# A change to a kernel

A Trainium2 kernel in raw Bass. Each change is traced through the code before it is run; then its result is given, and at the end why.

## The inputs

From the reference program:

~~~python
D_MODEL = 2048
BATCH = 1
SEQ = 256
DEPTH = 2
N_A = DEPTH // 2
N_B = DEPTH - N_A
A_QK_DIM = 128
A_V_DIM = 2 * A_QK_DIM
A_HEADS = D_MODEL // A_V_DIM
A_WIDTH = A_HEADS * A_V_DIM
B_HEAD_DIM = 128
B_HEADS = D_MODEL // B_HEAD_DIM
B_WIDTH = B_HEADS * B_HEAD_DIM
BLOCK = 128
NEG = -1e30
EPS = 1e-5
DN_ALPHA = (2.0 * DEPTH) ** 0.25
DN_BETA = (8.0 * DEPTH) ** -0.25
DEPTH_2 = 1
GRID_W = 64
CTX_LEN = 256
N_MIXERS = 2
S5_GROUP = 16
S5_GROUPS = D_MODEL // S5_GROUP
S5_STATE = 64
S5_DT_MIN = 0.001
S5_DT_MAX = 0.1
HG_HEADS = 16
HG_DK = D_MODEL // HG_HEADS
HG_DV = D_MODEL // HG_HEADS
HG_CHUNK = 32
MLP_HIDDEN = 4 * D_MODEL
NORM_EPS = 1e-6
_drawn_inputs = setup_inputs
def setup_inputs(seed=0):
    out = dict(first_inputs(seed))
    for name, value in second_inputs(seed + 1).items():
        if name != "x":
            out[name + "_2"] = value
    return out
def setup_inputs(seed=0):
    import zlib
    import numpy as np
    out = dict(_drawn_inputs(seed))
    spreads = {}
    factors = {'b_mod': 5.731,
     'a_lam_q1': 7.892,
     'a_lam_k1': 8.0,
     'a_lam_q2': 8.0,
     'a_lam_k2': 6.597,
     'a_subln_g': 25.873,
     'kv_b_mod': 8.0,
     'ctx_2': 83.456,
     'c_ctx_2': 158.848,
     'norm_mix_pre_2': 3.799,
     'norm_mix_post_2': 4.011,
     'norm_mlp_pre_2': 3.584,
     'norm_mlp_post_2': 4.133,
     's5_a_re_2': 200.0,
     's5_a_im_2': 3.732,
     's5_log_dt_2': 4.764,
     's5_b_re_2': 4.348,
     's5_b_im_2': 4.294,
     's5_c_re_2': 4.315,
     's5_c_im_2': 4.269}
    for name, (base, spread) in spreads.items():
        noise = np.random.default_rng([zlib.crc32(name.encode()), seed]).standard_normal(out[name].shape)
        drawn = base * np.exp(spread * noise) if base else spread * noise
        out[name] = __import__('jax').numpy.asarray(drawn.astype(out[name].dtype))
    for name, factor in factors.items():
        out[name] = (out[name] * factor).astype(out[name].dtype)
    return out
~~~

## The kernel

This version passes the check below. Parts that the changes do not touch are left out, as marked.

~~~python
import math
from contextlib import ExitStack
import concourse.bass as bass
from concourse import mybir
F32 = mybir.dt.float32
F32R = mybir.dt.float32r
ALU = mybir.AluOpType
ACT = mybir.ActivationFunctionType
AX = mybir.AxisListType.X
MUL, ADD, SUB, MAX, MIN = ALU.mult, ALU.add, ALU.subtract, ALU.max, ALU.min
D = 2048
KT = 16
# ... lines 13 to 19 left out
GA, GD, GC, GM, GV = (0, 1, 2), (0, 1, 2, 3), (5, 6), (4,), (0, 1, 2, 3, 5, 6)
GL, GT, GO = (0, 1), (2, 3), (2, 3, 5, 6)
class Turns:
    def __init__(self):
        self.at, self.turn, self.had = {}, {}, {}
    def use(self, key, group, dmas=1):
        k = self.turn.get(group, 0)
        self.turn[group] = k + 1
        place = group[k % len(group)]
        self.had[place] = self.had.get(place, 0) + dmas
        self.at[key] = (place, self.had[place])
class Order:
    def __init__(self, sems):
        self.sems, self.n, self.own = sems, {}, None
    def up(self, name):
        self.n[name] = self.n.get(name, 0) + 1
        self.own = (self.sems[name], self.n[name])
        return self.sems[name], 1
# ... lines 38 to 42 left out
MOD_END = {g: max(j for j, (h, _) in enumerate(MODS) if h == g) for g, _ in MODS}
MOD_FIRST = {g: min(j for j, (h, _) in enumerate(MODS) if h == g) for g, _ in MODS}
# ... lines 45 to 59 left out
FRONT = [(kind, 0, p) for kind in ("wout0", "q", "g", "k", "v", "wout1") for p in range(4)]
GLU = [(kind, 0, p) for p in range(4) for kind in ("value", "gate")]
MLP = [(kind, g, p) for g in range(4) for kind in ("in", "out") for p in range(4)]
STEPS = FRONT + GLU + MLP
# ... lines 64 to 69 stand in the diff
def tiles_by(part):
    return TILES_B + -(-(16 * N_PRE - TILES_B) * part // 96)
KK_AFTER = [min(16 * N_PRE, tiles_by(6 * (ch + 1)) + 2) for ch in range(16)]
def mod_done(group):
    return MOD_GROUPS.index(group) + 1
def tables():
    ring, bank = Turns(), Turns()
    slots = tuple(range(NSLOT))
    def load(*key):
        for q in range(4):
            ring.use((*key, q), slots)
    def mod(j):
        load("mod", j)
        bank.use(("mod", j), GM)
    def step(n):
        for q in range(4):
            if (n, q) in DVE_PART:
                ring.use(("mod", *DVE_PART[n, q]), slots)
            ring.use(("step", n, q), slots)
        for b in range(2):
            bank.use(("step", n, b), GD)
    def tile(i):
        pn, k = divmod(i, 16)
        if k == 0:
            for b in range(2):
                bank.use(("proj", pn, b), GD if pn < N_PRE else GL)
        if k % 4 == 0:
            ring.use(("proj", pn, k // 4), slots)
    for i in range(3):
        bank.use(("cols", i), GA)
# ... lines 100 to 144 left out
    for layer in range(2):
# ... lines 146 to 150 left out
        for n in (range(0, N_W1), range(N_W1, N_GLU))[layer]:
# ... lines 152 to 154 left out
            if n == N_K:
                bank.use(("zf",), GC)
# ... lines 157 to 164 left out
        for n in ("nFT", "FN"):
            bank.use((n,), GA)
        for t in range(35):
            if 0 <= t - 3 < 32:
                bank.use(("fo", t - 3), GC)
            if 0 <= t - 2 < 32:
                bank.use(("ft", t - 2), GT)
            if t < 32:
                bank.use(("fs", t), GL)
            if t in MOD_AT_B:
                mod(MOD_AT_B[t])
    bank.use(("ss", 1), GC)
    for pc in range(8):
        bank.use(("u", 1, pc), GC)
    for f in range(2):
        for i in range(8):
            ring.use(("ms", f, i), slots)
            bank.use(("vl", f, i), GV)
    for f in range(2):
        for i in range(4):
            for i2 in (i, i + 4):
                ring.use(("cl", f, i2), slots, 2)
            bank.use(("y", f, i), GD)
        for k in range(4 * f, 4 * f + 4):
# ... lines 189 to 197 stand in the diff
    return ring, bank
def build(nc, A, out):
    ctx = ExitStack()
    with ctx:
        ring_t, bank_t = tables()
        names = ["rows", "x", "ctx", "hc", "kk", "lam", "sub", "b", "c", "ar", "ai", "dt", "ms0", "ms1", "cl0", "cl1", "toep", "out", "bcg", "bcb",
                 "zf", "x_out", "x_back", "te0", "te1", "te2", "te3", "st0", "st1", "st2", "p0", "p1", "p2", "p3", "x1",
                 "dve", "act", "pool",
                 "ident", "cin", "cexp", "cact", "dtexp", "lam_cols", "scol", "mod_sum", "mod_bias", "Bbar", "taken", "half",
# ... lines 207 to 213 stand in the diff
        EMPTIED = [ctx.enter_context(nc.semaphore(f"bank{i}_emptied")) for i in range(7)]
        def landed(*key):
            i, n = ring_t.at[key]
            return LANDED[i], 16 * n
# ... lines 218 to 220 left out
        def emptied(*key):
            i, n = bank_t.at[key]
            return EMPTIED[i], n
        def fill(*key):
            return FILLED[bank_t.at[key][0]], 1
        def bank(*key):
            return banks[bank_t.at[key][0]]
        sb = lambda name, n: ctx.enter_context(nc.sbuf_tensor(name, [128, n], F32))
# ... lines 229 to 233 left out
        sm = sb("sm", 16 * 128)
        ident = sb("ident", 128)
# ... lines 236 to 238 left out
        st = sb("st", 256)
# ... lines 240 to 267 left out
        kk_d = nc.dram_tensor("corners", [128, 3840], F32).ap()
# ... lines 269 to 296 left out
        for name, src, n in vecs:
# ... lines 298 to 376 left out
        xv = tok2(0)
# ... lines 378 to 413 left out
        tz = sm[:, 1088:1120].rearrange("p (t h) -> p t h", t=2)
        zz = sm[:, 1120:1152].rearrange("p (t h) -> p t h", t=2)
        nFT = sm[:, 1408:1664]
        FN = sm[:, 1664:1696].rearrange("p (t h) -> p t h", t=2)
# ... lines 418 to 441 left out
        PHk, PLk, x_raw = DLk, HHk, kmaj(R3)
        PW, PG = HL[:, 1152:1152 + 512 * NT], WHI[:, 0:512 * NG]
        yN = y_mlp[:, :].rearrange("p (t n) -> p t n", t=2)
        aN = N1[:, :].rearrange("p (t n) -> p t n", t=2)
# ... lines 446 to 455 stand in the diff
            return [bank("step", n, b)[:, :] for b in range(2)]
        def whi(h):
            return (AW if h < 8 * N_GLU else WHI)[:, 1024 * (h % 4):1024 * (h % 4) + 1024].rearrange("p (k n) -> p k n", k=2)
        def raw_half(h):
# ... lines 460 to 478 left out
        part_no = {key: i + 1 for i, key in enumerate(part_of)}
        def spent(key):
            kind = key[0]
            if kind == "ms":
                return filled("vl", key[1], key[2])
            if kind == "cl":
                return filled("y", key[1], key[2] % 4)
            if kind == "step":
# ... lines 487 to 492 left out
        def sync_program(sp):
            order = list(ring_t.at)
            held = {}
            def place(*key):
                i = ring_t.at[key][0]
                if i in held:
                    sp.wait_ge(*spent(held[i]))
# ... lines 500 to 502 left out
            def load(key, W, k0, n0, q):
                dst, sem = place(*key, q)
                src = W[k0 + 512 * q:k0 + 512 * q + 512, n0:n0 + 512].rearrange("(k p) n -> p k n", p=128)
                sp.dma_start(dst.rearrange("p (k n) -> p k n", k=4), src).then_inc(sem, 16)
# ... lines 507 to 517 left out
            for dst, src in row_copies:
                sp.dma_start(dst, src).then_inc(S["rows"], 16)
# ... lines 520 to 531 left out
            sp.wait_ge(S["st0"], 16 * 6)
            sp.wait_ge(S["st1"], 16 * 5)
            sp.wait_ge(S["st2"], 16 * 5)
            sp.wait_ge(*filled("proj", 15, 1))
            sp.dma_start(reg(24576, 4096), proj_d[0]).then_inc(S["p0"], 16)
            sp.dma_start(reg(12288, 4096), proj_d[1]).then_inc(S["p1"], 16)
            sp.wait_ge(S["st0"], 16 * 8)
            sp.wait_ge(S["st1"], 16 * 8)
            sp.wait_ge(S["st2"], 16 * 8)
            sp.wait_ge(*filled("bl", 31, 1))
            sp.dma_start(reg(8192, 4096), proj_d[2]).then_inc(S["p2"], 16)
            sp.wait_ge(S["st0"], 16 * 11)
            sp.wait_ge(S["st1"], 16 * 11)
            sp.wait_ge(S["st2"], 16 * 10)
            sp.wait_ge(S["blm"], 32)
            sp.dma_start(reg(4096, 4096), proj_d[3]).then_inc(S["p3"], 16)
# ... lines 548 to 552 left out
            def step(n):
                kind, g, p = STEPS[n]
# ... lines 555 to 570 left out
            for n in range(N_W1, N_GLU):
                step(n)
                if n == N_W1:
                    sp.wait_ge(*filled("fo", 31))
                    sp.wait_ge(S["x_out"], 16)
                    sp.dma_start(reg(0, 4096), x_d).then_inc(S["x_back"], 16)
            sp.wait_ge(S["ms0"], 16 * 16)
            sp.wait_ge(S["ms1"], 16 * 16)
            def toep(f, i):
                e, g0 = toep_at(i), 8 * (8 * f + i)
                sp.dma_start(toep_rows(e), toep_d[:, 128 * g0:128 * g0 + 2048]).then_inc(S[f"te{e}"], 16)
            def cl(f, i):
                for i2 in (i, i + 4):
                    dst, sem = place("cl", f, i2)
                    c0 = 1024 * (8 * f + i2)
                    sp.dma_start(dst[:, 0:1024], cl_d[:, c0:c0 + 1024]).then_inc(sem, 16)
                    sp.dma_start(dst[:, 1024:2048], cl_d[:, 16384 + c0:16384 + c0 + 1024]).then_inc(sem, 16)
            sp.wait_ge(S["cl0"], 16 * 16)
            sp.wait_ge(S["cl1"], 16 * 16)
            sp.wait_ge(S["toep"], 16 * 64)
            sp.wait_ge(S["hc"], 16 * 8)
            for f in range(2):
                for i in range(8):
                    dst, sem = place("ms", f, i)
                    d0 = 64 * (i // 4) + 32 * f + 8 * (i % 4)
                    sp.dma_start(dst, m_state_d[:, d0 * 256:d0 * 256 + 2048]).then_inc(sem, 16)
# ... lines 597 to 601 left out
            sp.wait_ge(S["step"], 31)
# ... lines 603 to 605 left out
            sp.wait_ge(*filled("y", 0, 1))
# ... lines 607 to 610 left out
            sp.wait_ge(*filled("y", 0, 3))
            toep(1, 2)
            toep(1, 6)
            cl(1, 2)
            cl(1, 3)
# ... lines 616 to 625 stand in the diff
            def by_pair(dst, src, name):
                n = dst.shape[1] // 2
                for d_ in range(2):
                    for g2 in range(2):
                        g.dma_start(dst[64 * d_:64 * d_ + 64, n * g2:n * g2 + n],
                                    src[d_, 64 * g2:64 * g2 + 64]).then_inc(S[name], 16)
# ... lines 632 to 635 left out
            g.memset(ident[:, :], 0.0).then_inc(*o.up("pool"))
            g.wait_ge(*o.own)
            g.affine_select(out=ident[:, :], in_=ident[:, :], compare_op=ALU.not_equal, fill=1.0, base=0,
                            pattern=[[-1, 128]], channel_multiplier=1).then_inc(*o.up("ident"))
# ... lines 640 to 647 left out
            for r_, nm in enumerate(("re", "im")):
                by_pair(reg(R1 + 2048 * r_, 2048), A[f"s5_b_{nm}_2"][0].rearrange("d g p h -> d g (p h)"), "b")
            for r_, nm in enumerate(("re", "im")):
# ... lines 651 to 654 left out
            for i, n in enumerate(("a_lam_q1", "a_lam_k1", "a_lam_q2", "a_lam_k2")):
# ... lines 656 to 710 left out
            def norm_rows(l):
                g.dma_start(lnB, A["ln_b"][l:l + 1, :].to_broadcast([128, 2048])).then_inc(S["bcb"], 16)
                g.wait_ge(*filled("oT", l, 7))
                if l == 0:
                    g.dma_start(xv, A["x"][0].rearrange("(t p) n -> p t n", p=128)).then_inc(S["x1"], 16)
# ... lines 716 to 722 left out
            for q in range(8):
                g.wait_ge(*filled("step", N_Q + 4 + q, 1))
                for b in range(8):
                    dst = toep_d[16 * q:16 * q + 16].rearrange("h (a b x) -> b h a x", b=8, x=128)[b]
                    src = kk_d[16 * b:16 * b + 16].rearrange("h (a y) -> h a y", a=16)[:, :, 16 * (7 - q):16 * (7 - q) + 128]
                    g.dma_start(dst, src).then_inc(S["toep"], 16)
            g.wait_ge(*filled("fo", 31))
            norm_rows(1)
            for t2 in range(2):
                g.wait_ge(S["ln"], 3 + t2)
                for a_ in range(4):
                    p0 = 32 * a_ + 16 * t2
                    g.dma_start(HC[p0:p0 + 16], xv[:, t2, 512 * a_:512 * a_ + 512]).then_inc(S["hc"], 16)
        def scalar_program(a):
            o = Order(S)
            def act(dst, src, f, *to, **kw):
                return a.activation(dst, src, f, **kw).then_inc(*(to or o.up("act")))
            def copy(dst, src, *to):
                return a.copy(dst, src).then_inc(*(to or o.up("act")))
# ... lines 742 to 744 left out
            def own():
                a.wait_ge(*o.own)
            def rsqrt(dst, var, tmp, r):
                a.wait_ge(S["var"], r + 1)
                act(tmp, var, ACT.Ln)
                own()
                act(dst, tmp, ACT.Exp, *o.up("rs0"), scale=-0.5)
            def turned_in(which, dst, acol_, bcol_, n_scol):
                for k2 in range(1, 8, 2):
                    a.wait_ge(*filled("xt", which, k2))
                    if k2 == 1:
                        a.wait_ge(S["scol"], n_scol)
                    for j in range(2):
                        k = 2 * k2 + j
                        act(dst[:, k, :], bank("xt", which, k2)[:, 256 * j:256 * j + 256], ACT.Identity,
                            *(empty("xt", which, k2) if j else o.up("act")), scale=acol_[:, k:k + 1], bias=bcol_[:, k:k + 1])
                    yield k2
            def bcast(which, dst, *part):
                for q in part or range(4):
                    a.wait_ge(*filled("bc", which, q))
                    copy(dst[:, 512 * q:512 * q + 512], bank("bc", which, q)[:, :], *empty("bc", which, q))
            def to_T(layer):
                for k2 in range(8):
                    a.wait_ge(*filled("oT", layer, k2))
                    if layer == 0:
                        a.wait_ge(S["on"], min(2 * k2 + 2, 8))
                    copy(AHk[:, 2 * k2:2 * k2 + 2, :], bank("oT", layer, k2)[:, :].rearrange("p (j n) -> p j n", j=2), *o.up("oth"))
            def in_hi(dst, src, q):
                copy(quarter(dst, q), quarter(src, q), *o.up("hhi"))
            def w_hi(h):
                if h >= 8 * NS:
# ... lines 776 to 781 left out
            def round_of(n, last=False):
                for h in range(8 * n + 4, 8 * n + (8 if last else 12)):
                    if h == 8 * n + 11:
                        finish(n)
# ... lines 786 to 791 stand in the diff
                bs_ = step_banks(n)
                if kind == "q":
                    for j, b in enumerate(bs_):
                        k = 4 * p + 2 * j
                        a.wait_ge(*filled("step", n, j))
                        a.mul(qT[1][:, k:k + 2, :], b.rearrange("p (j n) -> p j n", j=2), QK_SCALE).then_inc(*empty("step", n, j))
                elif kind == "g":
                    for j, b in enumerate(bs_):
# ... lines 800 to 803 left out
                elif kind == "k":
                    for j, b in enumerate(bs_):
# ... lines 806 to 808 left out
                elif kind == "v":
                    if p == 0:
                        a.wait_ge(S["x_out"], 16)
                    for j, b in enumerate(bs_):
                        a.wait_ge(*filled("step", n, j))
                        copy(vN[1][:, j, cs], b, *empty("step", n, j))
                elif kind == "value":
                    for j, b in enumerate(bs_):
                        a.wait_ge(*filled("step", n, j))
                        if n == N_GLU and j == 0:
                            a.wait_ge(S["hlo"], 4 * OPERAND[N_GLU] + 4)
                        copy(aN[:, j, cs], b, *empty("step", n, j))
                elif kind == "gate":
                    for j, b in enumerate(bs_):
                        a.wait_ge(*filled("step", n, j))
                        if p:
                            a.wait_ge(S["gated"], 2 * p - 1 + j)
                        act(exs[j], b, ACT.Sigmoid, *empty("step", n, j))
                elif kind == "out" and gr == 0:
# ... lines 828 to 833 stand in the diff
                        a.wait_ge(*filled("step", n, j))
                        if i:
                            a.wait_ge(S["hid"], i + j - 1)
                        act(SQ[:, 512 * j:512 * j + 512], b, ACT.Relu, *empty("step", n, j))
# ... lines 838 to 855 left out
            def split_in(which, raw_, acol_, bcol_, n_scol, dst, first=8 * NS):
                for k2 in turned_in(which, raw_, acol_, bcol_, n_scol):
                    if k2 > 1:
                        a.wait_ge(*emptied("xt", which, k2 - 3))
                        own()
                        in_hi(dst, raw_, k2 // 2 - 1)
                        w_hi(first + k2 // 2 - 1)
                a.wait_ge(*emptied("xt", which, 6))
# ... lines 864 to 915 left out
            def turn(run):
                a.wait_ge(S["rstd"], run + 1)
                for q in range(1, 8, 2):
                    src, dst = row_of(run, q)
# ... lines 920 to 968 left out
            for t in range(21):
                if 0 <= t - 5 < 16:
# ... lines 971 to 976 left out
                    act(MSB[:, 1792:2048], b[:, 0:256], ACT.Square, *empty("ao", i), scale=r0,
                        accum_out=ssq_a[:, 2 * h + t2:2 * h + t2 + 1])
                if 0 <= t - 1 < 16:
# ... lines 980 to 982 left out
                    for c in range(2):
                        act(p[:, c, :], p[:, c, :], ACT.Exp, *o.up("aexp" if c else "act"), bias=s_[:, c:c + 1],
                            accum_out=s_[:, 2 + c:3 + c])
# ... lines 986 to 1039 left out
            def v_step(f, i):
                d_, sl, hf = i // 4, i // 2 % 2, i % 2
# ... lines 1042 to 1061 left out
            def squares(p):
                for j in range(2):
                    a.wait_ge(S["gated"], 2 * p + j + 1)
                    own()
                    act(SQ[:, 0:512], aN[:, j, 512 * p:512 * p + 512], ACT.Square, *o.up("gsq"),
                        accum_out=ssq_g[:, 4 * j + p:4 * j + p + 1])
            a.wait_ge(*filled("z", 7))
            a.wait_ge(S["step"], 62)
            for h in range(8 * N_GLU, 8 * N_GLU + 4):
                w_hi(h)
            for t in range(6):
# ... lines 1073 to 1078 left out
                    in_hi(HHk, zT, q)
                if t < 4:
                    if t == 0:
                        a.wait_ge(*emptied("z", 6))
                    own()
# ... lines 1084 to 1113 stand in the diff
                return v.tensor_tensor(dst, x, y, op).then_inc(*(to or o.up("dve")))
            def ts(dst, x, s1, s2, o1, o2, *to):
                if s2 is None:
                    return v.tensor_scalar(dst, x, s1, None, o1).then_inc(*(to or o.up("dve")))
                return v.tensor_scalar(dst, x, s1, s2, o1, o2).then_inc(*(to or o.up("dve")))
            def stt(dst, x, s1, y, o1, o2, *to):
                return v.scalar_tensor_tensor(out=dst, in0=x, scalar=s1, in1=y, op0=o1, op1=o2
                                              ).then_inc(*(to or o.up("dve")))
            def copy(dst, src, *to):
                return v.tensor_copy(dst, src).then_inc(*(to or o.up("dve")))
            def recip(dst, src, *to):
                return v.reciprocal(dst, src).then_inc(*(to or o.up("dve")))
# ... lines 1126 to 1128 left out
            def own():
                v.wait_ge(*o.own)
            def newton(dst, var, tmp, r, *to):
                v.wait_ge(S["rs0"], r + 1)
                tt(tmp, dst, dst, MUL)
                own()
                tt(tmp, tmp, var, MUL)
                own()
                ts(tmp, tmp, -0.5, 1.5, MUL, ADD)
                own()
                tt(dst, dst, tmp, MUL, *to)
            def turned_in(which, dst, acol_, bcol_):
                for k2 in range(0, 8, 2):
                    v.wait_ge(*filled("xt", which, k2))
                    if k2 == 0:
# ... lines 1144 to 1148 left out
                    yield k2
            def to_T(layer, *part):
                for k2 in part or range(8):
                    v.wait_ge(S["oth"], 8 * layer + k2 + 1)
                    tt(ALk[:, 2 * k2:2 * k2 + 2, :], bank("oT", layer, k2)[:, :].rearrange("p (j n) -> p j n", j=2),
                       AHk[:, 2 * k2:2 * k2 + 2, :], SUB, *empty("oT", layer, k2))
            def w_lo(h):
                if h >= 8 * NS:
# ... lines 1157 to 1159 left out
            def in_lo(dst, hi_, src, q, n):
                v.wait_ge(S["hhi"], 4 * OPERAND[n] + q + 1)
                own()
                tt(quarter(dst, q), quarter(src, q), quarter(hi_, q), SUB, *o.up("hlo"))
            def split_in(which, raw_, acol_, bcol_, hi_, dst, n, first=8 * NS):
                for k2 in turned_in(which, raw_, acol_, bcol_):
                    if k2:
                        v.wait_ge(*emptied("xt", which, k2 - 1))
                        in_lo(dst, hi_, raw_, k2 // 2 - 1, n)
                        w_lo(first + k2 // 2 - 1)
                v.wait_ge(*emptied("xt", which, 7))
                in_lo(dst, hi_, raw_, 3, n)
                w_lo(first + 3)
            def round_of(n, last=False):
                for h in range(8 * n + 4, 8 * n + (8 if last else 12)):
                    if h == 8 * n + 11:
                        finish(n)
                    w_lo(h)
                    if n < 8 and h % 2:
                        scan_ctx(1)
                    if n - n % 2 in DVE_MOD.values():
# ... lines 1181 to 1186 stand in the diff
                c_k, w_k = cwide[:, k, mod_c(j)], chunk("mod", j, k // 4)[:, k % 4, :]
                if k == 0 and j - 2 in DVE_MOD:
                    v.wait_ge(S["mod_sum"], j - 1)
                if k % 4 == 0:
                    v.wait_ge(*landed("mod", j, k // 4))
                own()
                to = o.up("dtaken" if k % 4 == 3 else "dve")
                if k == 0:
                    ts(mod_acc(j), w_k, c_k, None, MUL, None, *to)
                else:
                    stt(mod_acc(j), w_k, c_k, mod_acc(j), MUL, ADD, *to)
            def finish(n):
                kind, gr, p = STEPS[n]
                cs = slice(512 * p, 512 * p + 512)
                bs_ = step_banks(n)
                if kind in ("wout0", "wout1"):
                    for j, b in enumerate(bs_):
                        v.wait_ge(*filled("step", n, j))
                        own()
                        tt(res_tmp, b, bcA[:, cs], MUL, *empty("step", n, j))
                        own()
                        stt(xv[:, j, cs], xv[:, j, cs], ALPHA, res_tmp, MUL, ADD)
                        own()
                        v.bn_stats(bs[:, j, p, :], xv[:, j, cs]).then_inc(*o.up("dve"))
                elif kind == "g":
                    for j, b in enumerate(bs_):
                        v.wait_ge(S["gsil"], 2 * p + j + 1)
                        tt(gN[1][:, j, cs], b, exb[j], MUL, *empty("step", n, j))
                elif kind == "gate":
                    for j in range(2):
# ... lines 1217 to 1222 stand in the diff
                        if gr == 1:
# ... lines 1224 to 1229 stand in the diff
                        sq = SQ[:, 512 * j:512 * j + 512]
                        v.wait_ge(*emptied("step", n, j))
                        tt(sq, sq, sq, MUL, *o.up("relu2"))
                    for j in range(2):
# ... lines 1234 to 1436 left out
            v.wait_ge(S["ident"], 1)
            v.tensor_reduce(mask16[:, 0:16], ident[:, :].rearrange("p (b h) -> p h b", b=8), AX, ADD).then_inc(*o.up("dve"))
# ... lines 1439 to 1441 left out
            def cmul(xr, xi, Lv, nd, T, d0, outr, outi, tmp, neg, name):
                o4 = lambda y: y.rearrange("p (d t h) -> p d t h", d=nd, t=T)
                X = lambda x: x[:, d0:d0 + nd, :].unsqueeze(2).to_broadcast([128, nd, T, 16])
# ... lines 1445 to 1489 left out
            v.reduce_sum(ls[:, 0:1], lamv[:, 0:128], AX).then_inc(*o.up("dve"))
            v.reduce_sum(ls[:, 1:2], lamv[:, 256:384], AX).then_inc(*o.up("lamx"))
# ... lines 1492 to 1511 left out
            def turn(run):
                v.wait_ge(S["rstd"], run + 1)
                for q in range(0, 8, 2):
                    src, dst = row_of(run, q)
# ... lines 1516 to 1588 left out
            for t in range(21):
# ... lines 1590 to 1606 left out
                if 0 <= t - 1 < 16:
# ... lines 1608 to 1621 left out
                    v.tensor_reduce(s_[:, 0:2], p, AX, MAX, negate=True).then_inc(*o.up("amax"))
# ... lines 1623 to 1638 left out
            def layer_norm(l):
# ... lines 1640 to 1648 left out
                for t2 in range(2):
                    for op, sc_, row in ((SUB, mv[:, t2, 0:1], lnG), (MUL, st[:, 6 + t2:7 + t2], lnB)):
                        own()
                        for hf in range(2):
                            cs = slice(1024 * hf, 1024 * hf + 1024)
# ... lines 1654 to 1656 left out
            v.wait_ge(*emptied("bc", "m0g", 3))
            for n in range(N_W1):
# ... lines 1659 to 1666 left out
                elif n == N_K:
                    v.wait_ge(*emptied("xt", "q", 7))
# ... lines 1669 to 1693 left out
            for t in range(35):
                if 0 <= t - 3 < 32:
# ... lines 1696 to 1698 left out
                    cs = slice(128 * h, 128 * h + 128)
# ... lines 1700 to 1704 left out
                if 0 <= t - 1 < 32:
# ... lines 1706 to 1715 left out
                    v.tensor_reduce(s_[:, 0:1], p, AX, MAX, negate=True).then_inc(*o.up("fmax"))
# ... lines 1717 to 1719 left out
            v.tensor_reduce(of_row, ident[:, :].rearrange("p (c q) -> p q c", q=8), AX, ADD).then_inc(*o.up("dve"))
            v.memset(sm[:, 1168:1424], 0.0).then_inc(*o.up("dve"))
# ... lines 1722 to 1726 left out
            v.wait_ge(*emptied("bc", "m1g", 3))
# ... lines 1728 to 1731 left out
            v.memset(ones, 1.0).then_inc(*o.up("ones"))
# ... lines 1733 to 1762 left out
            for h in range(8 * N_GLU, 8 * N_GLU + 4):
                w_lo(h)
            for t in range(6):
                if 0 <= t - 2 < 4:
# ... lines 1767 to 1771 left out
                    in_lo(HLk, HHk, zT, q, N_GLU)
                if t < 4:
                    z, e_ = reg(4096 + 1024 * t, 1024), reg(8192 + 1024 * t, 1024)
                    v.wait_ge(S["gq"], t + 1)
                    ts(e_, e_, 0.044715, 1.0, MUL, ADD)
                    own()
                    tt(e_, e_, z, MUL, *o.up("gx"))
            mod_bias("m2b")
            own()
# ... lines 1781 to 1813 stand in the diff
                if n == max(DVE_MOD.values()) + 3:
# ... lines 1815 to 1829 stand in the diff
            def tr(dst, src, k=128):
                return p.transpose(dst, src, ident[0:k, 0:k])
            said = {}
            def room(*key):
                i = bank_t.at[key][0]
                if i in said:
                    p.wait_ge(*emptied(*said[i]))
                said[i] = key
            def sums(j):
                group, nt = MODS[j]
                if j in DVE_MOD:
                    p.wait_ge(S["dtaken"], 4 * list(DVE_MOD).index(j) + 4)
                    p.wait_ge(S["ones"], 1)
# ... lines 1843 to 1848 left out
                for i in range(4):
                    c0 = 256 + 2 * (nt + i) if group == "m2a" else mod_base(j) + i
                    rows, by = (mod_acc(j), ones) if j in DVE_MOD else (ROWS, sel[:, c_])
                    t = mm(MB0[:, c0:c0 + c_.stop - c_.start], rows[:, 128 * i:128 * i + 128], by, True, True)
                t.then_inc(S["mod_sum"], 1)
            def mod(j):
                if j and j - 1 not in [MOD_END[g_] for g_ in SUMMED]:
                    sums(j - 1)
                for q in range(4):
                    w = chunk("mod", j, q)
                    p.wait_ge(*landed("mod", j, q))
                    if q == 0:
                        room("mod", j)
# ... lines 1862 to 1867 stand in the diff
                    room(*key)
                    for j in range(2):
                        for t2 in range(2):
                            k = 2 * k2 + j
                            t = tr(bank(*key)[:, 256 * j + 128 * t2:256 * j + 128 * t2 + 128],
                                   src[:, t2, 128 * k:128 * k + 128])
                    t.then_inc(*fill(*key))
            def to_T(layer, *part):
                for k2 in part or range(8):
                    key = ("oT", layer, k2)
                    if layer == 0:
                        p.wait_ge(S["on"], k2 + 1)
                    room(*key)
                    for j in range(2):
                        for t2 in range(2):
                            k = 2 * k2 + j
                            t = tr(bank(*key)[:, 256 * j + 128 * t2:256 * j + 128 * t2 + 128],
                                   oN[layer][:, t2, 128 * k:128 * k + 128])
                    t.then_inc(*fill(*key))
            def bcast(which, colap, *part):
                for q in part or range(4):
                    room("bc", which, q)
                    for j in range(4):
                        k = 4 * q + j
                        t = mm(bank("bc", which, q)[:, 128 * j:128 * j + 128],
                               colap[:, k:k + 1].to_broadcast([128, 128]), ident[:, :], True, True)
                    t.then_inc(*fill("bc", which, q))
            def multiply(n):
                kind, gr, pn = STEPS[n]
                a_hi, a_lo = (AHk, ALk) if n < N_GLU else (DHk, DLk) if kind == "out" else (HHk, HLk)
                for j in range(2):
                    room("step", n, j)
                for r in range(8):
# ... lines 1901 to 1904 left out
                    if kind == "out" and r % 2 == 0:
                        p.wait_ge(S["hid"], 8 * gr + r + 2)
# ... lines 1907 to 1913 left out
                    if kind in TURNED:
                        for cb in range(4):
# ... lines 1916 to 1921 left out
                            if r == 7 and cb % 2:
                                t.then_inc(*fill("step", n, cb // 2))
                    else:
                        for j in range(2):
# ... lines 1926 to 1930 left out
                            if r == 7:
                                t.then_inc(*fill("step", n, j))
                    if r < 7:
                        t.then_inc(S["half"], 1)
            def pre_tile(i):
# ... lines 1936 to 1943 left out
                for b in range(2):
# ... lines 1945 to 1954 left out
                    if k == 15:
                        t.then_inc(*fill("proj", pn, b))
                if k < 15:
                    t.then_inc(S["tile"], 1)
            p.wait_ge(S["ident"], 1)
            p.wait_ge(S["rows"], 16 * len(row_copies))
            for i in range(3):
                m = min(128, ncol - 128 * i)
                room("cols", i)
                tr(bank("cols", i)[:, 0:m], reg(128 * i, 128)[0:m, :], k=m).then_inc(*fill("cols", i))
            p.wait_ge(S["cact"], 2)
            for j in range(8):
# ... lines 1967 to 1970 left out
                if j == 4:
# ... lines 1972 to 1975 left out
                    t.then_inc(*fill("lam"))
            sums(MOD_END["m0s"])
            turn_in(0, x0, range(6, 8))
            def state(i):
# ... lines 1980 to 1983 left out
                for j in range(4):
                    h = 4 * h4 + j
                    for g2 in range(2):
                        src = craw[:, r_, g2, h, :] if i >= 8 else braw[:, r_, g2, :, h]
                        t = mm(bank("st", w, i % 8)[64 * g2:64 * g2 + 64, 128 * j:128 * j + 128], src, ident[:, :], True, True)
                t.then_inc(*fill("st", w, i % 8))
            def corners(ch):
# ... lines 1991 to 2000 left out
                t.then_inc(*fill("kk", ch))
# ... lines 2002 to 2012 left out
            def u_turn(run, pc):
# ... lines 2014 to 2022 left out
                t.then_inc(*fill("u", run, pc))
            def u_sums(run):
                room("ss", run)
                if run == 0:
                    p.wait_ge(S["sq"], 1)
                    p.wait_ge(S["sq_even"], 1)
                    mm(bank("ss", 0)[:, 0:8], sel[:, :], ssu, True, True).then_inc(*fill("ss", 0))
                else:
# ... lines 2031 to 2034 left out
                    t.then_inc(*fill("ss", 1))
# ... lines 2036 to 2040 left out
            t.then_inc(*fill("fu"))
# ... lines 2042 to 2048 left out
            def v_chunk(key, mv, Uv, d0):
# ... lines 2050 to 2058 left out
                t.then_inc(*fill(*key))
            for b in range(33):
                if b < 32:
                    p.wait_ge(S["blm"], b + 1)
                    for r in range(2):
# ... lines 2064 to 2066 left out
                        t.then_inc(*fill("bl", b, r))
# ... lines 2068 to 2078 left out
            for t_ in range(21):
                if 0 <= t_ - 5 < 16:
# ... lines 2081 to 2089 left out
                    t.then_inc(*fill("ao", i))
                if 0 <= t_ - 4 < 16:
# ... lines 2092 to 2096 left out
                    t.then_inc(*fill("at", i))
                if t_ < 16:
# ... lines 2099 to 2104 left out
                    t.then_inc(*fill("as", t_))
# ... lines 2106 to 2109 left out
            for n in range(N_W1):
# ... lines 2111 to 2115 left out
                elif n == N_K:
                    turn_in("k", xv)
                    p.wait_ge(S["zf"], 32)
                    p.wait_ge(*emptied("xt", "k", 6))
                    p.wait_ge(*emptied("xt", "k", 7))
# ... lines 2121 to 2125 left out
                    t.then_inc(*fill("zf"))
# ... lines 2127 to 2133 left out
            t.then_inc(*fill("nFT"))
# ... lines 2135 to 2138 left out
            t.then_inc(*fill("FN"))
            p.wait_ge(*emptied("FN"))
            for t_ in range(35):
                if 0 <= t_ - 3 < 32:
# ... lines 2143 to 2149 left out
                    t.then_inc(*fill("fo", i))
                if 0 <= t_ - 2 < 32:
# ... lines 2152 to 2156 left out
                    t.then_inc(*fill("ft", i))
                if t_ < 32:
# ... lines 2159 to 2165 left out
                    mm(b[:, 0:w_], ident[0:16, h:h + 1].to_broadcast([16, 128]), nFT[0:16, 0:w_], False, True
                       ).then_inc(*fill("fs", t_))
# ... lines 2168 to 2184 left out
            for f in range(2):
                p.wait_ge(S["step"], 31 * (f + 1))
                for i in range(4):
# ... lines 2188 to 2197 left out
                    room("y", f, i)
                    for j in range(4):
                        out_ = [b[32 * n:32 * n + 32, 128 * j:128 * j + 128] for n in range(4)]
                        for d_ in range(2):
                            for r_ in range(2):
                                for n, (i2, g2) in enumerate(four):
                                    h2 = slice(64 * g2, 64 * g2 + 64)
                                    s_ = Hs[h2, f, 32 * d_:32 * d_ + 32, r_, 4 * i2 + j]
                                    mm(out_[n], s_, cl[i2][h2, d_, j, r_, :], d_ == 0 and r_ == 0, False)
                        for n, (i2, g2) in enumerate(four):
                            t = mm(out_[n], UL[:, 32 * f + 4 * i2 + j + 64 * g2, :], wt[i2][:, 2 * (4 * g4 + j) + g2, :], False, True)
                    t.then_inc(*fill("y", f, i))
                for i in (2, 3):
                    p.wait_ge(*emptied("y", f, i))
                for k in range(4 * f, 4 * f + 4):
                    room("z", k)
                    for q in range(4):
                        t = tr(bank("z", k)[:, 128 * q:128 * q + 128], Y[:, k // 2, 4 * (k % 2) + q, :, :].rearrange("p g h -> p (g h)"))
                    t.then_inc(*fill("z", k))
            for n in range(N_GLU, N_MLP):
# ... lines 2218 to 2234 stand in the diff
        @block.sync
        def _(e):
            sync_program(e)
        @block.gpsimd
# ... lines 2239 to 2254 left out
def kernel(**inputs):
# ... lines 2256 to 2260 left out
    for name in _INS:
        a = _np.ascontiguousarray(inputs[name])
        arrays[f"in_{name}"] = a
        args[name] = nc.dram_tensor(f"in_{name}", a.shape, mybir.dt.from_np(a.dtype), kind="ExternalInput").ap()
    out = nc.dram_tensor("out_0", (1, 256, 2048), F32, kind="ExternalOutput").ap()
# ... lines 2266 to 2268 left out
~~~

## The check

Each version is built for the chip and then run in the instruction-level simulator with its race detector on. The run must end, and the outputs must be finite and agree with the reference within bounds. A version can fail by a data race, a semaphore race, a deadlock, NaN or inf, wrong values, a read of memory that it has not written, or a refusal by the build. The simulator fills memory that was never written with NaN and refuses most reads of bytes that still belong to an earlier tile. The race detector takes semaphore waits and drains, with what follows from them, as order. Queue order serves between TensorE's matmuls and transposes, except in the row-tile case below; on another engine it does not order a compute instruction's write after an earlier compute instruction's read, whatever the distance. It also counts as data races, when nothing orders them, two engines on one PSUM bank and 32-partition quadrant, reads included; two matmuls from different row tiles of one tiling mode into one bank and quadrant; and two Pool instructions in which different Q7 cores both read or both write the same 16 partitions, the cores being counted from each operand's start partition. A wait on an engine's compute instruction covers its earlier compute instructions. Most reads of SBUF or PSUM bytes last written under another tensor's name are refused, padding included.

## Change 1, to the kernel above

~~~diff
--- before.py
+++ after.py
@@ -64,6 +64,7 @@
 N_Q, N_K, N_W1, N_GLU, N_MLP, NS = 4, 12, 20, len(FRONT), len(FRONT) + len(GLU), len(STEPS)
 DVE_MOD = {48 + i: n for i, n in enumerate((24, 26, 28, 30, 40, 42, 44, 46))}
 DVE_PART = {(n + (c + 1) // 2, 2 - c % 2 * 2): (j, c) for j, n in DVE_MOD.items() for c in range(4)}
+ROW_AT = {N_GLU: "mix", NS - 6: "mlp"}
 TURNED = ("q", "k", "in")
 TURNS_AT = ((0, 1, 2), (3,), (4, 5), (6,), (7,), (), (), ())
 OPERAND = {"pre": 0, N_Q: 1, N_K: 2, N_GLU: 3, N_MLP: 4}
@@ -189,9 +190,9 @@
             bank.use(("z", k), GD)
     for n in range(N_GLU, NS):
         step(n)
-        if n in (N_GLU + 2, NS - 3):
+        if n in ROW_AT:
             for q in range(4):
-                bank.use(("bc", "mlp" if n == NS - 3 else "mix", q), GC)
+                bank.use(("bc", ROW_AT[n], q), GC)
         if n == N_MLP - 1:
             for k in range(8):
                 bank.use(("xt", "mlp", k), GA)
@@ -207,7 +208,7 @@
                  "tile", "thi", "tlo", "gsig", "bd", "clm", "mask", "lamx", "lame", "acol", "sq", "sq_even", "var", "rs0", "rstd", "u_made", "fu", "ss_rows", "turn_v", "turn_a", "blm",
                  "amax", "aexp", "amix", "on", "res", "ln", "gsil", "zt", "zl", "lf", "fmax", "fexp", "step",
                  "gq", "gx", "gs", "gz", "oth", "hhi", "hlo", "whi", "wlo", "gated", "gsq", "relu2", "hidhi", "hid",
-                 "pcol", "xn", "xres", "xsq", "ones", "dtaken", "dmod"]
+                 "pcol", "xn", "xres", "xsq", "ysq", "ones", "dtaken", "dmod"]
         S = {n: ctx.enter_context(nc.semaphore(n)) for n in names}
         LANDED = [ctx.enter_context(nc.semaphore(f"ring{i}_landed")) for i in range(NSLOT)]
         FILLED = [ctx.enter_context(nc.semaphore(f"bank{i}_filled")) for i in range(7)]
@@ -446,10 +447,12 @@
         SQ = sm[:, 0:1024]
         exs = [sm[:, 1024 + 512 * j_:1536 + 512 * j_] for j_ in range(2)]
         ones = st[:, 250:251]
-        ssq_g = st[:, 128:136]
+        ssq_g, ssq_x = st[:, 128:136], st[:, 8:12]
+        diag = [sm[:, 1024 + 128 * t2:1152 + 128 * t2] for t2 in range(2)]
         pcol, pcol2 = st[:, 64:80], st[:, 80:96]
         row_mix, row_mlp = reg(20480, 2048), N1[:, 0:2048]
         junk_mix, junk_mlp = reg(22528, 2048), N1[:, 2048:4096]
+        row_halves = [(t2, slice(1024 * hf, 1024 * hf + 1024)) for t2 in range(2) for hf in range(2)]
         def quarter(a, q):
             return a[:, 4 * q:4 * q + 4, :]
         def step_banks(n):
@@ -616,10 +619,10 @@
             for n in range(N_GLU, NS):
                 step(n)
             out_v = out[0].rearrange("(t p) n -> p t n", p=128)
-            for t2 in range(2):
-                sp.wait_ge(S["xres"], 3 + t2)
-                sp.dma_start(out_v[:, t2, :], xv[:, t2, :]).then_inc(S["out"], 16)
-            sp.wait_ge(S["out"], 32)
+            for i, (t2, cs) in enumerate(row_halves):
+                sp.wait_ge(S["xres"], 5 + i)
+                sp.dma_start(out_v[:, t2, cs], xv[:, t2, cs]).then_inc(S["out"], 16)
+            sp.wait_ge(S["out"], 16 * 4)
             assert not order
         def gpsimd_program(g):
             o = Order(S)
@@ -786,6 +789,12 @@
                     w_hi(h)
                 if last:
                     finish(n)
+            def mlp_squares(p):
+                for j in range(2):
+                    a.wait_ge(*emptied("step", NS - 4 + p, j))
+                    own()
+                    act(junk_mlp[:, 0:512], yN[:, j, 512 * p:512 * p + 512], ACT.Square, *o.up("ysq"),
+                        accum_out=ssq_g[:, 4 * j + p:4 * j + p + 1])
             def finish(n):
                 kind, gr, p = STEPS[n]
                 cs = slice(512 * p, 512 * p + 512)
@@ -828,6 +837,8 @@
                     for j, b in enumerate(bs_):
                         a.wait_ge(*filled("step", n, j))
                         copy(yN[:, j, cs], b, *empty("step", n, j))
+                elif kind == "out" and gr == 3 and p:
+                    mlp_squares(p - 1)
                 elif kind == "in":
                     i = 2 * (4 * gr + p)
                     for j, b in enumerate(bs_):
@@ -1084,30 +1095,28 @@
                     act(reg(8192 + 1024 * t, 1024), reg(4096 + 1024 * t, 1024), ACT.Square, *o.up("gq"))
             for n in range(N_GLU, N_MLP):
                 round_of(n)
-                if n == N_GLU + 2:
+                if n in ROW_AT:
                     bcast("mix", row_mix)
                 if n % 2 == 0 and n > N_GLU:
                     squares((n - N_GLU) // 2 - 1)
             a.preload_act_table_set(logs)
             squares(3)
             rsqrt(st[:, 0:2], st[:, 2:4], st[:, 4:6], 5)
-            for t2 in range(2):
-                a.wait_ge(S["xres"], t2 + 1)
-                own()
-                act(junk_mix, xv[:, t2, :], ACT.Square, *o.up("xsq"), accum_out=st[:, 2 + t2:3 + t2])
-            rsqrt(st[:, 0:1], st[:, 2:3], st[:, 4:5], 6)
-            rsqrt(st[:, 1:2], st[:, 3:4], st[:, 5:6], 7)
-            a.wait_ge(S["xn"], 1)
+            for i, (t2, cs) in enumerate(row_halves):
+                a.wait_ge(S["xres"], i + 1)
+                own()
+                act(junk_mix[:, cs], xv[:, t2, cs], ACT.Square, *o.up("xsq"), accum_out=ssq_x[:, i:i + 1])
+                if i == 2:
+                    rsqrt(st[:, 12:13], st[:, 2:3], st[:, 4:5], 6)
+            rsqrt(st[:, 13:14], st[:, 3:4], st[:, 5:6], 7)
+            a.wait_ge(S["xn"], 2)
             split_in("mlp", raw, pcol, M("m2", 48), 4, HHk)
             for n in range(N_MLP, NS):
                 round_of(n)
-                if n == NS - 3:
+                if n in ROW_AT:
                     bcast("mlp", row_mlp)
-            for t2 in range(2):
-                a.wait_ge(*emptied("step", NS - 1, 1))
-                own()
-                act(junk_mlp, yN[:, t2, :], ACT.Square, *o.up("xsq"), accum_out=st[:, 2 + t2:3 + t2])
-                rsqrt(st[:, t2:t2 + 1], st[:, 2 + t2:3 + t2], st[:, 4 + t2:5 + t2], 8 + t2)
+            mlp_squares(3)
+            rsqrt(st[:, 0:2], st[:, 2:4], st[:, 4:6], 8)
         def vector_program(v):
             o = Order(S)
             def tt(dst, x, y, op, *to):
@@ -1181,6 +1190,12 @@
                         mod_piece(n, h - 8 * n - 4)
                 if last:
                     finish(n)
+            def by_row(dst, p, row, squared, spread_, js=range(2)):
+                cs = slice(512 * p, 512 * p + 512)
+                v.wait_ge(*emptied("bc", spread_, 3))
+                for j in js:
+                    v.wait_ge(S[squared], 2 * p + j + 1)
+                    tt(dst[:, j, cs], dst[:, j, cs], row[:, cs], MUL)
             def mod_piece(n, s):
                 j = next(j_ for j_, n_ in DVE_MOD.items() if n_ == n - n % 2)
                 k = 8 * (n % 2) + s
@@ -1217,6 +1232,8 @@
                         v.wait_ge(*emptied("step", n, j))
                         own()
                         tt(aN[:, j, cs], aN[:, j, cs], exs[j], MUL, *o.up("gated"))
+                    if p:
+                        by_row(aN, p - 1, row_mix, "gsq", "mix")
                 elif kind == "out" and gr:
                     for j, b in enumerate(bs_):
                         v.wait_ge(*filled("step", n, j))
@@ -1224,6 +1241,8 @@
                             v.wait_ge(*emptied("step", n - 8, j))
                         own()
                         tt(yN[:, j, cs], b, yN[:, j, cs], ADD, *empty("step", n, j))
+                    if gr == 3 and p:
+                        by_row(yN, p - 1, row_mlp, "ysq", "mlp")
                 elif kind == "in":
                     i = 2 * (4 * gr + p)
                     for j in range(2):
@@ -1781,33 +1800,38 @@
             tt(pcol, M("m2", 32), C("npost"), MUL, *o.up("pcol"))
             for n in range(N_GLU, N_MLP):
                 round_of(n)
-            def add_gated(src, tmp_, t2):
-                for hf in range(2):
-                    cs = slice(1024 * hf, 1024 * hf + 1024)
-                    stt(tmp_[:, t2, cs], src[:, t2, cs], st[:, t2:t2 + 1], row[:, cs], MUL, MUL)
-                own()
-                for hf in range(2):
-                    cs = slice(1024 * hf, 1024 * hf + 1024)
-                    tt(xv[:, t2, cs], xv[:, t2, cs], tmp_[:, t2, cs], ADD, *o.up("xres" if hf else "dve"))
-            v.wait_ge(S["gsq"], 8)
-            v.reduce_sum(st[:, 2:4], ssq_g.rearrange("p (t n) -> p t n", t=2), AX).then_inc(*o.up("dve"))
-            own()
-            ts(st[:, 2:4], st[:, 2:4], 1.0 / D, 1e-6, MUL, ADD, *o.up("var"))
-            newton(st[:, 0:2], st[:, 2:4], st[:, 4:6], 5)
-            v.wait_ge(*emptied("bc", "mix", 3))
-            row = row_mix
-            own()
-            add_gated(aN, yN, 0)
-            add_gated(aN, yN, 1)
-            for t2 in range(2):
-                v.wait_ge(S["xsq"], t2 + 1)
-                ts(st[:, 2 + t2:3 + t2], st[:, 2 + t2:3 + t2], 1.0 / D, 1e-6, MUL, ADD, *o.up("var"))
-                newton(st[:, t2:t2 + 1], st[:, 2 + t2:3 + t2], st[:, 4 + t2:5 + t2], 6 + t2)
-                own()
-                ts(yN[:, t2, :], xv[:, t2, :], st[:, t2:t2 + 1], None, MUL, None, *o.up("xn" if t2 else "dve"))
+            def row_factors(dst, row, squared, spread_, r):
+                by_row(dst, 3, row, squared, spread_, (0,))
+                v.wait_ge(S[squared], 8)
+                v.reduce_sum(st[:, 2:4], ssq_g.rearrange("p (t n) -> p t n", t=2), AX).then_inc(*o.up("dve"))
+                own()
+                ts(st[:, 2:4], st[:, 2:4], 1.0 / D, 1e-6, MUL, ADD, *o.up("var"))
+                by_row(dst, 3, row, squared, spread_, (1,))
+                newton(st[:, 0:2], st[:, 2:4], st[:, 4:6], r)
+                own()
+            def add_scaled(src, i):
+                t2, cs = row_halves[i]
+                stt(xv[:, t2, cs], src[:, t2, cs], st[:, t2:t2 + 1], xv[:, t2, cs], MUL, ADD, *o.up("xres"))
+            def x_factor(t2):
+                newton(st[:, 12 + t2:13 + t2], st[:, 2 + t2:3 + t2], st[:, 4 + t2:5 + t2], 6 + t2)
+                own()
+                ts(diag[t2], ident[:, :], st[:, 12 + t2:13 + t2], None, MUL, None, *o.up("xn"))
+            def x_var(t2):
+                v.wait_ge(S["xsq"], 2 * t2 + 2)
+                ts(st[:, 2 + t2:3 + t2], ssq_x[:, 2 * t2:2 * t2 + 1], ssq_x[:, 2 * t2 + 1:2 * t2 + 2], 1.0 / D, ADD, MUL)
+                own()
+                ts(st[:, 2 + t2:3 + t2], st[:, 2 + t2:3 + t2], 1e-6, None, ADD, None, *o.up("var"))
+            row_factors(aN, row_mix, "gsq", "mix", 5)
+            for i in range(3):
+                add_scaled(aN, i)
+            x_var(0)
+            add_scaled(aN, 3)
+            x_factor(0)
             mod_bias("m2d")
             own()
             stt(pcol, M("m2", 64), 1.0, C("mpre"), ADD, MUL, *o.up("scol"))
+            x_var(1)
+            x_factor(1)
             split_in("mlp", raw, pcol, M("m2", 48), HHk, HLk, N_MLP)
             for n in range(N_MLP, NS):
                 round_of(n)
@@ -1815,15 +1839,9 @@
                     mod_bias("m2c")
                     own()
                     tt(pcol2, M("m2", 80), C("mpost"), MUL, *o.up("pcol"))
-            row = row_mlp
-            for t2 in range(2):
-                v.wait_ge(S["xsq"], 3 + t2)
-                ts(st[:, 2 + t2:3 + t2], st[:, 2 + t2:3 + t2], 1.0 / D, 1e-6, MUL, ADD, *o.up("var"))
-                newton(st[:, t2:t2 + 1], st[:, 2 + t2:3 + t2], st[:, 4 + t2:5 + t2], 8 + t2)
-            v.wait_ge(*emptied("bc", "mlp", 3))
-            own()
-            add_gated(yN, yN, 0)
-            add_gated(yN, yN, 1)
+            row_factors(yN, row_mlp, "ysq", "mlp", 8)
+            for i in range(4):
+                add_scaled(yN, i)
         def tensor_program(p):
             def mm(dst, l_, r_, start, stop):
                 return p.matmul(dst, l_, r_, start=start, stop=stop, skip_group_check=True)
@@ -1862,6 +1880,18 @@
                     for i in range(4):
                         t = mm(bank("mod", j)[32 * i:32 * i + 32, :], cwide[:, 4 * q + i, :], w[:, i, :], q == 0, q == 3)
                     t.then_inc(*(fill("mod", j) if q == 3 else (S["taken"], 1)))
+            def turn_scaled():
+                for k2 in range(8):
+                    key = ("xt", "mlp", k2)
+                    room(*key)
+                    for t2 in range(2):
+                        if k2 == 0:
+                            p.wait_ge(S["xn"], t2 + 1)
+                        for j in range(2):
+                            k = 2 * k2 + j
+                            t = mm(bank(*key)[:, 256 * j + 128 * t2:256 * j + 128 * t2 + 128], xv[:, t2, 128 * k:128 * k + 128],
+                                   diag[t2], True, True)
+                    t.then_inc(*fill(*key))
             def turn_in(which, src, part=range(8)):
                 for k2 in part:
                     key = ("xt", which, k2)
@@ -2218,17 +2248,16 @@
                 multiply(n)
                 if n - 2 in DVE_MOD.values():
                     sums(48 + (n - 2 - N_GLU) // 2)
-                if n == N_GLU + 2:
+                if n in ROW_AT:
                     p.wait_ge(S["pcol"], 1)
                     bcast("mix", pcol)
             sums(MOD_END["m2d"])
-            p.wait_ge(S["xn"], 1)
-            turn_in("mlp", yN)
+            turn_scaled()
             for n in range(N_MLP, NS):
                 multiply(n)
                 if n > N_MLP + 2 and n - 2 in DVE_MOD.values():
                     sums(next(j for j, n_ in DVE_MOD.items() if n_ == n - 2))
-                if n == NS - 3:
+                if n in ROW_AT:
                     p.wait_ge(S["pcol"], 2)
                     bcast("mlp", pcol2)
         block = ctx.enter_context(nc.Block())
~~~

### Trace

1. Hunks in order.
 - `ROW_AT`: FRONT has 24 steps, GLU 8, MLP 32, so N_GLU=24, N_MLP=32, NS=64 and ROW_AT={24:"mix", 58:"mlp"}.
 - `tables()`: "bc" bank uses (banks 5 and 6) move from 26 to 24 and from 61 to 58.
 - Names: `ysq` added.
 - Views: `ssq_x`=st[8:12], `diag`=sm[1024:1280], `row_halves`.
 - Sync: four half-row output DMAs.
 - Scalar: `mlp_squares`, half-row squares, one final rsqrt.
 - Vector: `by_row`, `row_factors`, `add_scaled`, `x_var`, `x_factor`.
 - Tensor: `turn_scaled`, a matmul against `diag`, replaces the transpose of `yN`; the broadcasts move.

2. Bank order for the moved broadcasts. Table: after `step(24)`, four uses on GC. Tensor: `multiply(24)`, then `bcast("mix", pcol)`. Scalar: `round_of(24)`, then its bcast. All three agree, and 58 likewise. For q=2, `room` waits for the scalar copy of q=0. Scalar reaches it after `finish(24)`, whose fills come from `multiply(24)`. No cycle.

3. Are the columns ready earlier? `pcol` is incremented before vector's GLU loop, so value 1 precedes step 24. `pcol2` comes after vector's round 46+3=49, and tensor waits for 2 after step 58. The later overwrite of `pcol` under "scol" follows `emptied("bc","mix",3)`, so tensor has read it.

4. Are the row buffers free two or three steps sooner? `row_mlp` is N1[0:2048], the same memory as aN[:,0,:]. Steps 58 and 59 are still "in" steps using HHk/HLk. Those same operands served GLU while aN was being written, so they cannot lie in N1. The out operands already coexisted with `row_mlp` at step 61. The last aN reads are `add_scaled(aN,3)`, covered by scalar's `wait_ge(S["xn"],2)`. `row_mix` is written after `finish(24)`, which waits for all four hlo quarters; the complete map of `reg` is left out, but no printed later reader of 20480:22528 conflicts.

5. Could `by_row` overwrite aN before it is squared? n=27 (p=1): by_row(0) waits gsq 1 and 2. Scalar runs squares(0) after round 26, on gated 1 and 2 from n=25. n=29: gsq 3,4 from squares(1) after round 28. n=31: gsq 5,6 from squares(2) after round 30. Piece 3: j=0 waits 7, j=1 waits 8, both from squares(3) on gated 7,8. Each gsq wait covers scalar's read and, transitively, vector's own earlier write. The gated increments precede by_row in each finish, so scalar's gate waits cannot form a loop with it.

6. MLP counterpart. n=61: vector adds into yN for p=1, then by_row(0) waits ysq 1,2 and bc "mlp" emptied. Scalar `finish(61)` runs mlp_squares(0), waiting `emptied("step",60,j)`, supplied by vector's `finish(60)`. n=63 handles piece 2. After the loop, mlp_squares(3) waits on step 63 and gives ysq 7,8. The vector adds that scalar's squares wait for come before the by_row that awaits those squares, hence no cycle. The `out and gr==3` branch follows `gr==0`, and no shadowing occurs. `own()` separates the junk writes. Reuse of ssq_g is ordered because vector's first reduce precedes var 6, which scalar awaited.

7. Counts for var and rs0. Mix row_factors gives var 6 (r=5), x_var(0) 7, x_var(1) 8, mlp 9 (r=8). The rsqrt calls await 6, 7, 8 and 9, and newton awaits rs0 at those same values. The removed tenth has no remaining waiter.

8. Does the interleaving between the norms block? Vector makes xres 1,2,3; x_var(0) waits xsq 2. Scalar makes xsq 1,2 from xres 1,2. At i=2 it squares on xres 3, then rsqrt waits var 7, which vector gives after xsq 2. Vector proceeds to xres 4, then waits rs0 7. Then scol, xsq 4, var 8, rs0 8 and xn 2. Tensor's sums for m2d need no xn, so mod_bias clears. Every wait has an earlier supplier.

9. Small operands. x_var forms (a+b)·(1/D), then own(), then adds 1e-6. The pointer scalar is [128,1] fp32 in SBUF. newton(5) is closed by own() before st[2:3] is rewritten. Scalar's write of st[4:5] for r=6 follows var 7, which covers vector's earlier reads of it. st[12:14] are written by scalar's Exp first. In add_scaled, newton's factor and all by_row products are covered by the final own(). Other owners of st[8:14] are left out; none printed is live here.

10. diag and turn_scaled. `diag` overlaps exs[0]. Its last readers are the gated tt's at n=31, followed by several own() waits; scalar's sigmoid was awaited before those. Later steps use only SQ=sm[0:1024]. `ident` is complete. The product is xv_block.T @ diag: out[feature, token] = x·r[token], which matches scaling then transposing. At k2=0, t2=0 waits xn 1 and t2=1 waits xn 2; vector's increments cover xv and diag. Four start=True groups share one bank in disjoint 128-column ranges and none accumulates. The Trainium skill's PSUM page says `first_mm` clears bits and not data, so earlier quarters survive. 256·1+128·1+128=512 fp32 fits the bank.

11. In-place xv. Is xv overwritten while being read? Scalar's squares read each half after its xres, and tensor's reads finish before the xt fills; the final add_scaled(yN,i) follows both. In the scaled sum, x + (y·row)·r equals the former y·r·row + x up to rounding.

12. Output. xres is 4 after the mix, then 5..8 for the final halves. DMA i waits 5+i and reads a half that vector no longer writes. Four DMAs give 64=16·4. The sole incrementer of xres is vector, so each threshold names one write.

13. Weighing: the riskiest new access is vector's in-place product on aN/yN while scalar squares the same columns. It is closed by `v.wait_ge(S[squared], 2 * p + j + 1)` with its emptied-row wait. The remaining doubt is the unprinted layout of reg and st. A clean run is forecast.

Verdict before the run: it passes the check (chance of passing: 86 in 100).

### Result

The version passed the check. It also gave the right result on a Trainium2 chip.

## Why change 1 passed

A near version read memory that it had not written, or went out of bounds:

~~~text
RuntimeError: Attempt to read data for sbuf tensor st (id: 13) accessed memory that's uninitialized
~~~

From that version to this one:

~~~diff
--- before.py
+++ after.py
@@ -1108,6 +1108,6 @@
                 act(junk_mix[:, cs], xv[:, t2, cs], ACT.Square, *o.up("xsq"), accum_out=ssq_x[:, i:i + 1])
                 if i == 2:
-                    rsqrt(st[:, 0:1], st[:, 2:3], st[:, 4:5], 6)
-            rsqrt(st[:, 1:2], st[:, 3:4], st[:, 5:6], 7)
+                    rsqrt(st[:, 12:13], st[:, 2:3], st[:, 4:5], 6)
+            rsqrt(st[:, 13:14], st[:, 3:4], st[:, 5:6], 7)
             a.wait_ge(S["xn"], 2)
             split_in("mlp", raw, pcol, M("m2", 48), 4, HHk)
~~~

The passing version gives the normalisation of x its own factor columns, `st[:, 12:13]` and `st[:, 13:14]`, apart from the mix factors in `st[:, 0:2]`. `x_factor` on the vector engine runs `newton(st[:, 12 + t2:13 + t2], ...)`, whose first operation after its wait, `tt(tmp, dst, dst, MUL)`, reads `dst`, the columns that `newton` is to refine. Another engine must therefore have written those columns first. `rsqrt(st[:, 12:13], st[:, 2:3], st[:, 4:5], 6)` and `rsqrt(st[:, 13:14], st[:, 3:4], st[:, 5:6], 7)` do so through the scalar `ACT.Exp`, which increments `rs0`. `newton` waits `rs0` at `r + 1`, so 7 and 8.

The near version differs only in these two destinations: it writes `st[:, 0:1]` and `st[:, 1:2]`. The `rs0` counts are the same, so the waits are met, but nothing printed has written `st[:, 12:14]`. The message names tensor `st` and uninitialized memory; the refused instruction is likely that first multiply in `x_factor(0)`. The deciding rule is the simulator's refusal to read unwritten bytes, stated by the check and the message. A semaphore value proves that an instruction ran, and says nothing of which columns it wrote. What the near version does on a chip is not run.

The trace in hindsight. The forecast was right. Step 9 decided it with "st[12:14] are written by scalar's Exp first", and step 7 matched the `rs0` counts, 7 and 8 for these two factors. Steps 4 and 9 rested partly on left-out lines: the full map of `reg` and the other owners of `st[8:14]`. The result settles both for this version, since it passed the check and was right on a chip. Step 13 ranked the in-place product on `aN`/`yN` as the riskiest access, while the near version broke at the new factor columns, which step 9 had covered in one sentence without quoting the two `rsqrt` lines."}

To carry over. When a change moves a small per-partition value to new columns and one engine refines in place what another engine seeded, compare the columns in the producer's call with those in the consumer's call; matching semaphore counts do not show that they agree.
